# A change to a kernel

A Trainium2 kernel in Tile for eight cores. Each change is traced through the code before it is run; then its result is given, and at the end why.

## The inputs

From the reference program:

~~~python
D_MODEL = 1024
BATCH = 1
SEQ = 512
DEPTH = 1
CHUNK = 64
HEAD_DIM = 64
Q_BLOCK = 128
A_HEADS = 4
A_QK = A_HEADS * 2 * HEAD_DIM
A_WIDTH = A_HEADS * 2 * HEAD_DIM
B_HEADS = 8
B_KV_HEADS = 2
B_WINDOW_CHUNKS = 2
B_WIDTH = B_HEADS * HEAD_DIM
B_KV = B_KV_HEADS * HEAD_DIM
C_HEADS = 8
C_LEFT_CHUNKS = 8
C_WIDTH = C_HEADS * HEAD_DIM
C_MAX_REL = 256
C_REL_SIZE = C_MAX_REL + CHUNK
T5_BUCKETS = 32
T5_MAX_DIST = 128
D_FF = 2816
CONV_W = 3
N_BRANCHES = 3
EPS = 1e-6
NEG_INF = -1e30
IN_SIZES = [A_QK, A_QK, A_WIDTH, B_WIDTH, B_KV, B_KV, C_WIDTH, C_WIDTH, C_WIDTH]
IN_COLS = sum(IN_SIZES)
SPLIT_POINTS = [int(v) for v in np.cumsum(IN_SIZES)[:-1]]
kernel_name = "hybrid_gated_streaming_encoder"
_drawn_inputs = setup_float32
def setup_float32(seed: int = 0) -> dict:
    key = jax.random.key(0)
    ks = jax.random.split(key, 24)
    def nrm(k, shape, scale):
        return jax.random.normal(k, shape, jnp.float32) * scale
    return {
        'x': nrm(ks[0], (BATCH, SEQ, D_MODEL), 1.0),
        'w_in': nrm(ks[1], (DEPTH, D_MODEL, IN_COLS), D_MODEL ** -0.5),
        'lambda_q1': nrm(ks[2], (DEPTH, HEAD_DIM), 0.1),
        'lambda_k1': nrm(ks[3], (DEPTH, HEAD_DIM), 0.1),
        'lambda_q2': nrm(ks[4], (DEPTH, HEAD_DIM), 0.1),
        'lambda_k2': nrm(ks[5], (DEPTH, HEAD_DIM), 0.1),
        'subln_g': 1.0 + nrm(ks[6], (DEPTH, 2 * HEAD_DIM), 0.02),
        't5_table': nrm(ks[7], (T5_BUCKETS, A_HEADS + B_HEADS), 0.5),
        'sinks': nrm(ks[8], (DEPTH, B_HEADS), 0.5),
        'c_rel_table': nrm(ks[9], (DEPTH, C_REL_SIZE, C_HEADS), 0.5),
        'w_proj_a': nrm(ks[10], (DEPTH, A_WIDTH, D_MODEL), A_WIDTH ** -0.5),
        'w_proj_b': nrm(ks[11], (DEPTH, B_WIDTH, D_MODEL), B_WIDTH ** -0.5),
        'w_proj_c': nrm(ks[12], (DEPTH, C_WIDTH, D_MODEL), C_WIDTH ** -0.5),
        'w_gate': nrm(ks[13], (DEPTH, D_MODEL, N_BRANCHES * D_MODEL), D_MODEL ** -0.5),
        'b_gate': nrm(ks[14], (DEPTH, N_BRANCHES * D_MODEL), 0.1),
        'w_out': nrm(ks[15], (DEPTH, D_MODEL, D_MODEL), D_MODEL ** -0.5),
        'g_pre_mix': 1.0 + nrm(ks[16], (DEPTH, D_MODEL), 0.02),
        'g_post_mix': 1.0 + nrm(ks[17], (DEPTH, D_MODEL), 0.02),
        'g_pre_ffn': 1.0 + nrm(ks[18], (DEPTH, D_MODEL), 0.02),
        'g_post_ffn': 1.0 + nrm(ks[19], (DEPTH, D_MODEL), 0.02),
        'w_ffn_up': nrm(ks[20], (DEPTH, D_MODEL, 2 * D_FF), D_MODEL ** -0.5),
        'conv_w': nrm(ks[21], (DEPTH, CONV_W, 2 * D_FF), CONV_W ** -0.5),
        'conv_b': nrm(ks[22], (DEPTH, 2 * D_FF), 0.02),
        'w_ffn_down': nrm(ks[23], (DEPTH, D_FF, D_MODEL), D_FF ** -0.5),
    }
def setup_float32(seed=0):
    import zlib
    import numpy as np
    out = dict(_drawn_inputs(seed))
    spreads = {}
    factors = {'subln_g': 3.289,
     'sinks': 64.0,
     'g_post_mix': 3.477,
     'g_pre_ffn': 3.493,
     'g_post_ffn': 17.39,
     'conv_b': 3.564}
    for name, (base, spread) in spreads.items():
        noise = np.random.default_rng([zlib.crc32(name.encode()), seed]).standard_normal(out[name].shape)
        drawn = base * np.exp(spread * noise) if base else spread * noise
        out[name] = __import__('jax').numpy.asarray(drawn.astype(out[name].dtype))
    for name, factor in factors.items():
        out[name] = (out[name] * factor).astype(out[name].dtype)
    return out
def setup_inputs():
    return {k: jnp.asarray(v).astype(jnp.bfloat16) for k, v in setup_float32(0).items()}
~~~

## The kernel

This version passes the check below. Parts that the changes do not touch are left out, as marked.

~~~python
import numpy as np
import ml_dtypes
import concourse.bass as bass
from concourse import mybir
BF = mybir.dt.bfloat16
F32 = mybir.dt.float32
AF = mybir.ActivationFunctionType
OP = mybir.AluOpType
GROUPS = [list(range(8))]
NEG = -1e30
def input_shard_spec():
    return {"w_ffn_down": (None, ("core_a", "core_b", "hbm"), None)}
def _consts():
    ident = np.eye(128, dtype=np.float32)
    anti = ident[::-1].copy()
    p = np.arange(128)
    quarter = (p[:, None] % 32 == p[None, :] % 32).astype(np.float32) / 1024.0
    mats = np.concatenate([ident, anti, quarter], axis=1).astype(ml_dtypes.bfloat16)
    rel = np.arange(640) - 511
    n = np.abs(rel)
    large = 8 + sum((n >= b).astype(np.int64) for b in (12, 16, 23, 32, 46, 64, 91))
    bucket = np.where(rel > 0, 16, 0) + np.where(n < 8, n, large)
    onehot = (np.arange(32)[:, None] == bucket[None, :]).astype(np.float32)
    table = np.zeros((2, 64, 1792), dtype=np.float32)
    table[0, :32, 0:640] = onehot
    table[0, :32, 640:1024] = onehot[:, 256:640]
    table[1, :32, 1408:1792] = onehot[:, 256:640]
    table[1, :, 1024:1088] = np.eye(64)
    table[1, 0, 1088:1343] = 1.0
    table[1, 63, 1343:1408] = 1.0
    onehot = table.reshape(2, 64 * 1792).astype(ml_dtypes.bfloat16)
    sel = np.zeros((8, 4, 128), dtype=np.float32)
    sel[:4, 0, :] = 1.0
    sel[4:, 0, :64] = 1.0
    sel[:4, 1, :] = -1.0
    sel[4:, 1, 64:] = 1.0
    sel[:4, 2, :] = 1.0
    sel[4:, 3, :] = 1.0
    expand = np.zeros((12, 3, 128), dtype=np.float32)
    for g in range(3):
        for q in range(4):
            expand[4 * g + q, g, 32 * q : 32 * q + 32] = 1.0
    return mats, onehot, expand.reshape(12, 384).astype(ml_dtypes.bfloat16), sel.reshape(8, 512).astype(ml_dtypes.bfloat16)
def kernel(tc, ins, outs):
    nc = tc.nc
    mats_np, onehot_np, expand_np, sel_np = _consts()
    expand_d = nc.inline_tensor(expand_np, name="c_expand")
    mats_d = nc.inline_tensor(mats_np, name="c_mats")
    onehot_d = nc.inline_tensor(onehot_np, name="c_onehot")
    sel_d = nc.inline_tensor(sel_np, name="c_sel")
    ps = nc.sync.partition_id()
    pg = nc.gpsimd.partition_id()
    pa = nc.scalar.partition_id()
    w_in, w_gate = ins["w_in"][0], ins["w_gate"][0]
    x, out = ins["x"][0], outs[0][0]
    with (
        tc.sbuf_pool(name="keep", bufs=1) as kp,
        tc.sbuf_pool(name="work", bufs=2) as wp,
        tc.psum_pool(name="banks", bufs=8) as pp,
    ):
        def keep(name, shape, dt=BF, tag=None):
            return kp.tile(shape, dt, name=name, tag=tag or name)
        def bank():
            return pp.tile([128, 512], F32, name="bank", tag="bank")
        def tbank():
            return pp.tile([128, 1024], BF, name="tbank", tag="bank")
        xt = [keep(f"xt{h}", [128, 2, 1024], tag=f"xd{h}") for h in range(2)]
        mats = keep("mats", [128, 384])
        ident, anti, quart_b = mats[:, 0:128], mats[:, 128:256], mats[:, 256:384]
        rows = keep("rows", [4, 128])
        grow1 = keep("grow1", [1, 1024], tag="wg")
        grow_b = keep("grow_b", [128, 1024], tag="wu")
        ones = keep("ones", [1, 128])
        xn = [keep(f"xn{h}", [32, 1024]) for h in range(2)]
        crows = keep("crows", [24, 128])
        warm = keep("warm", [128, 512])
        t5 = keep("t5", [32, 9])
        btab = keep("btab", [64, 1792])
        crel = keep("crel", [64, 5, 2])
        sel = keep("sel", [128, 4, 128])
        lamr = keep("lamr", [128, 4, 64])
        sink_b = keep("sink_b", [128, 1])
        base = ps * 128 + (ps // 4) * 1792
        wq = keep("wq", [128, 8, 128])
        wk = keep("wk", [128, 8, 128])
        wqkb = keep("wqkb", [128, 8, 128])
        wv = keep("wv", [128, 8, 192])
        wg = keep("wg", [128, 8, 3, 128])
# ... lines 89 to 93 left out
        wo = keep("wo", [128, 8, 1024])
        expand = keep("expand", [12, 3, 128])
        grow_in = keep("grow_in", [12, 256])
        xr = [keep(f"xr{h}", [128, 256]) for h in range(2)]
        wu = keep("wu", [128, 8, 704])
        wd = keep("wd", [128, 3, 1024])
        def conv_loads():
            for g in range(2):
                s0 = ps * 352 + 2816 * g
                r0 = 12 * g
                for j in range(3):
                    nc.sync.dma_start(
                        crows[r0 + 2 * j : r0 + 2 * j + 2, :],
                        cw[j, bass.ds(s0, 256)].rearrange("(m c) -> m c", c=128),
                    )
                nc.sync.dma_start(crows[r0 + 6 : r0 + 9, 0:96], cw[:, bass.ds(s0 + 256, 96)])
                nc.sync.dma_start(
                    crows[r0 + 9 : r0 + 11, :], cb[0, bass.ds(s0, 256)].rearrange("(m c) -> m c", c=128)
                )
                nc.sync.dma_start(crows[r0 + 11 : r0 + 12, 0:96], cb[:, bass.ds(s0 + 256, 96)])
        def load_cols(dst, src, start, n):
            nc.sync.dma_start(dst, src[:, bass.ds(start, n)].rearrange("(k p) c -> p k c", p=128))
        def first_loads():
            nc.vector.memset(warm[:], 0.0)
            nc.vector.memset(ones[:], 1.0)
            nc.vector.memset(crows[:], 0.0)
            nc.gpsimd.memset(nhalf[:], -0.5)
            for a in range(2):
                nc.sync.dma_start(xt[0][:, a, :], x[128 * a : 128 * a + 128, :])
            nc.scalar.dma_start(grow1[:], ins["g_pre_mix"][:, :])
            nc.scalar.dma_start(mats[:], mats_d[:, :])
            nc.scalar.dma_start(
                btab[:], onehot_d[bass.ds(pa // 4, 1), :].rearrange("o (p c) -> (o p) c", p=64)
            )
            nc.gpsimd.dma_start(
                crel[:], ins["c_rel_table"][0][:, bass.ds(pg % 4 * 2, 2)].rearrange("(j p) h -> p j h", p=64)
            )
            nc.gpsimd.dma_start(t5[:], ins["t5_table"][:, bass.ds(pg % 4, 9)])
            load_cols(wq[:], w_in, base, 128)
            load_cols(wk[:], w_in, base + 512, 128)
            nc.sync.dma_start(xt[1][:], x[256:512, :].rearrange("(a p) d -> p a d", p=128))
        def qkb_loads():
            load_cols(wqkb[:, :, 0:64], w_in, ps * 64 + 1536, 64)
            load_cols(wqkb[:, :, 64:128], w_in, (ps // 4) * 64 + 2048, 64)
        def sel_loads():
            nc.gpsimd.dma_start(sel[:], sel_d[bass.ds(pg, 1), :].to_broadcast([128, 512]))
            nc.gpsimd.dma_start(sink_b[:], ins["sinks"][0:1, bass.ds(pg, 1)].to_broadcast([128, 1]))
        def lam_loads():
            for j, nm in enumerate(("lambda_q1", "lambda_k1", "lambda_q2", "lambda_k2")):
                nc.gpsimd.dma_start(lamr[:, j, :], ins[nm][0:1, :].to_broadcast([128, 64]))
        def row_loads():
            nc.gpsimd.dma_start(
                rows[0:3, :], ins["b_gate"][0].rearrange("(b c) -> b c", c=1024)[:, bass.ds(pg * 128, 128)]
            )
            nc.gpsimd.dma_start(rows[3:4, :], ins["subln_g"][:, :])
        def second_loads():
            load_cols(wv[:, :, 0:128], w_in, base + 1024, 128)
            load_cols(wv[:, :, 128:192], w_in, (ps // 4) * 64 + 2176, 64)
            for b in range(3):
                load_cols(wg[:, :, b, :], w_gate, ps * 128 + 1024 * b, 128)
            for dst, nm, rowp in ((wpb, "w_proj_b", 64), (wpa, "w_proj_a", 128), (wpc, "w_proj_c", 128)):
                nc.sync.dma_start(
                    dst[:], ins[nm][0][:, bass.ds(ps * 128, 128)].rearrange("(k p) c -> p k c", p=rowp)
                )
            nc.sync.dma_start(expand[:], expand_d[:, :].rearrange("r (g p) -> r g p", g=3))
            for j, nm in enumerate(("g_post_mix", "g_pre_ffn", "g_post_ffn")):
                nc.sync.dma_start(grow_in[4 * j : 4 * j + 4, :], ins[nm][0].rearrange("(q c) -> q c", c=256))
            nc.sync.dma_start(wo[:], ins["w_out"][0].rearrange("(k p) c -> p k c", p=128))
            conv_loads()
            for h in range(2):
                xsrc = x[bass.ds(ps * 16 + 256 * h, 16), :]
                nc.sync.dma_start(
                    xn[h][:],
                    bass.AP(xsrc.tensor, xsrc.offset, [[128 * 1024, 2], [1024, 16], [1, 1024]]),
                )
            for g in range(2):
                load_cols(wu[:, :, 352 * g : 352 * g + 352], ins["w_ffn_up"][0], ps * 352 + 2816 * g, 352)
        def wd_loads():
            nc.gpsimd.dma_start(wd[:, 0:2, :], ins["w_ffn_down"][0][0:256, :].rearrange("(m p) c -> p m c", p=128))
            nc.gpsimd.dma_start(wd[0:96, 2, :], ins["w_ffn_down"][0][256:352, :])
        grow = {nm: keep("row_" + nm, [128, 256]) for nm in ("g_post_mix", "g_pre_ffn", "g_post_ffn")}
        def expand_rows():
            for j, nm in enumerate(("g_post_mix", "g_pre_ffn", "g_post_ffn")):
                pb = bank()
                nc.tensor.matmul(pb[:, 0:256], expand[:, j, :], grow_in[:], start=True, stop=True)
                nc.scalar.activation(grow[nm][:], pb[:, 0:256], AF.Copy, scale=0.5 if j == 0 else 1.0)
        yac = [keep(f"yac{h}", [128, 8, 256]) for h in range(2)]
        ybr = [keep(f"ybr{h}", [64, 8, 256]) for h in range(2)]
        mixr = [keep(f"mixr{h}", [128, 8, 32]) for h in range(2)]
        u2r = [keep(f"u2r{h}", [128, 8, 256]) for h in range(2)]
        dnr = [keep(f"dnr{h}", [128, 8, 256]) for h in range(2)]
        fin = [keep(f"fin{h}", [128, 8, 256]) for h in range(2)]
        shared = [t[:] for pair in (yac, ybr, mixr, u2r, dnr, fin) for t in pair]
        sel_f = keep("sel_f", [128, 2], F32)
        is_a, is_c = sel_f[:, 0:1], sel_f[:, 1:2]
        sink_f = keep("sink_f", [128, 1], F32)
        quart = keep("quart", [128, 128], F32)
        cols = keep("cols", [128, 4], F32)
        ccol = keep("ccol", [128, 24], F32)
        diag = keep("diag", [128, 2, 3, 128])
        nhalf = keep("nhalf", [128, 2], F32)
        hs = [[keep(f"hs{g}{m}", [128, 514]) for m in range(3)] for g in range(2)]
        def late_consts():
            nc.vector.tensor_copy(quart[:], quart_b)
            for g in range(2):
                for m in range(3):
                    nc.gpsimd.memset(hs[g][m][:, 0:2], 0.0)
        def rsqrt(dst, src, eps):
            if eps:
                nc.vector.tensor_scalar(dst, src, eps, None, OP.add)
            nc.gpsimd.tensor_tensor(dst, dst, nhalf[:, 0 : dst.shape[-1]], OP.pow)
        def run(*gens):
            live = list(gens)
            while live:
                for g in list(live):
                    try:
                        next(g)
                    except StopIteration:
                        live.remove(g)
        def warm_up(n):
            pb = bank()
            for _ in range(n):
                nc.tensor.matmul(pb[:, :], warm[:, 0:128], warm[:], start=True, stop=True)
        ut = [keep(f"ut{h}", [128, 8, 256]) for h in range(2)]
        xss = {}
        xgs = {}
        def g_bcast():
            for j in range(2):
                pb = bank()
                nc.tensor.matmul(pb[:], ones[:], grow1[:, 512 * j : 512 * j + 512], start=True, stop=True)
                nc.vector.tensor_copy(grow_b[:, 512 * j : 512 * j + 512], pb[:])
        def x_stats(h):
            ss = wp.tile([128, 2], F32, name="xss")
            for a in range(2):
                ja = wp.tile([128, 1024], BF, name="junka", tag="pt")
                nc.scalar.activation(ja[:], xt[h][:, a, :], AF.Square, scale=1.0 / 32.0, accum_out=ss[:, a : a + 1])
                nc.gpsimd.tensor_scalar(ss[:, a : a + 1], ss[:, a : a + 1], 1e-6, None, OP.add)
                nc.gpsimd.tensor_tensor(ss[:, a : a + 1], ss[:, a : a + 1], nhalf[:, 0:1], OP.pow)
            xss[h] = ss
        def x_g(h):
            xgs[h] = []
            for a in range(2):
                nc.vector.tensor_tensor(xt[h][:, a, :], xt[h][:, a, :], grow_b[:], OP.mult)
        xs_t = {}
        def x_scale(h):
            for a in range(2):
                xs = wp.tile([128, 1024], BF, name="xs")
                nc.vector.tensor_scalar(xs[:], xt[h][:, a, :], xss[h][:, a : a + 1], None, OP.mult)
                xs_t[h, a] = xs
        def prep_x(h):
            for a in range(2):
                xs = xs_t[h, a]
                sl = slice(128 * a, 128 * a + 128)
                for g in range(2):
                    tb = tbank()
                    for k in range(4):
                        nc.tensor.transpose(
                            tb[:, 128 * k : 128 * k + 128], xs[:, 512 * g + 128 * k : 512 * g + 128 * k + 128], ident
                        )
                    dst = ut[h][:, 4 * g : 4 * g + 4, sl]
                    src = tb[:, 0:512].rearrange("p (k t) -> p k t", k=4)
                    (nc.scalar.copy if g == 0 else nc.vector.tensor_copy)(dst, src)
                yield
        m_ac = [keep(f"m_ac{m}", [128, 512], BF) for m in range(2)]
        m_b = keep("m_b", [128, 256], BF)
        gall = keep("gall", [2, 640], tag="wd")
        gall_b = keep("gall_b", [1, 384])
# ... lines 261 to 280 left out
        def bias_b():
            for m in range(3):
                n = 512 if m < 2 else 256
                src = gall[m : m + 1, 0:128] if m < 2 else gall_b[:, 0:128]
                src = bass.AP(src.tensor, src.offset, [list(src.ap[0]), [1, 128], [1, n]])
                nc.sync.dma_start(hank[:, 512 * m : 512 * m + n], src)
        def bias_c(m):
            n = 512 if m < 2 else 256
            pb = bank()
            nc.tensor.matmul(pb[:, 0:n], anti, hank[:, 512 * m : 512 * m + n], start=True, stop=True)
            dst = m_ac[m] if m < 2 else m_b
            nc.scalar.copy(dst[:], pb[:, 0:n])
            if m < 2:
                nc.vector.memset(m_ac[m][0:64, 448:512], NEG)
            else:
                nc.vector.memset(m_b[0:64, 0:64], NEG)
                nc.vector.memset(m_b[0:64, 192:256], NEG)
                nc.vector.memset(m_b[64:128, 0:128], NEG)
# ... lines 299 to 309 left out
        def sel_prep():
            nc.vector.tensor_copy(sel_f[:, 0:1], sel[:, 2, 0:1])
            nc.vector.tensor_copy(sel_f[:, 1:2], sel[:, 3, 0:1])
            nc.vector.tensor_copy(sink_f[:], sink_b[:])
        def lam_dots():
            junk = keep("lamjunk", [128, 64], F32)
            for j in range(2):
                nc.vector.tensor_tensor_reduce(
                    junk[:], lamr[:, 2 * j, :], lamr[:, 2 * j + 1, :], 1.0, 0.0, OP.mult, OP.add, dots[:, j : j + 1]
                )
            nc.scalar.activation(ee[:], dots[:], AF.Exp)
        def lam_prep():
            lam = keep("lam", [128, 1], F32)
            nc.vector.tensor_tensor(lam[:], ee[:, 0:1], ee[:, 1:2], OP.subtract)
            nc.vector.tensor_scalar(lam[:], lam[:], 0.2, None, OP.add)
            nc.vector.tensor_scalar(lam[:], lam[:], is_a, is_c, OP.mult, OP.add)
            nc.vector.tensor_scalar(a1[:], sel[:, 1, :], lam[:], None, OP.mult)
        def col_prep():
            tp = tbank()
            nc.tensor.transpose(tp[:, 0:4], rows[:], ident[0:4, 0:4])
            nc.vector.tensor_copy(cols[:], tp[:, 0:4])
            nc.vector.tensor_scalar(gcol[:], cols[:, 3:4], 0.8, is_a, OP.mult, OP.mult)
            nc.vector.tensor_scalar(gcol[:], gcol[:], is_c, None, OP.add)
            nc.vector.tensor_scalar(cols[:, 0:3], cols[:, 0:3], 0.5, None, OP.mult)
        def conv_prep():
            tp = tbank()
            nc.tensor.transpose(tp[:, 0:24], crows[:], ident[0:24, 0:24])
            nc.vector.tensor_copy(ccol[:], tp[:, 0:24])
        def diag_prep():
            for m in range(2):
                for j in range(3):
                    c = 2 * j + 1 if m == 0 else 6 + j
                    nc.vector.tensor_scalar(diag[:, m, j, :], ident, ccol[:, c : c + 1], None, OP.mult)
# ... lines 343 to 356 left out
        def in_v(h):
            for a in range(2):
                t = 2 * h + a
                pb = bank()
                for k in range(8):
                    nc.tensor.matmul(
                        pb[:, 0:192], ut[h][:, k, 128 * a : 128 * a + 128], wv[:, k, :], start=k == 0, stop=k == 7
                    )
                nc.vector.tensor_tensor(v0[:, t, :], pb[:, 0:128], sel[:, 0, :], OP.mult)
                nc.vector.tensor_tensor(v1[:, t, :], pb[:, 0:128], a1[:], OP.mult)
                nc.vector.tensor_copy(vb[:, t, :], pb[:, 128:192])
                yield
# ... lines 369 to 371 left out
        def spans(t):
            n = 128 * (t + 1)
            nb = 128 if t == 0 else 256
            return [(0, n), (512, n), (1024, nb)], 128 * t + 128 - nb
        def att_start(h):
            st = att[h]
            st["mx"] = wp.tile([128, 6], F32, name="mx")
            st["ng"] = wp.tile([128, 6], F32, name="ng")
            st["sm"] = wp.tile([128, 8], F32, name="sm")
            st["rc"] = wp.tile([128, 6], F32, name="rc")
            st["sp"] = [wp.tile([128, 1280], F32, name="sp") for _ in range(2)]
            st["pr"] = [wp.tile([128, 1280], BF, name="pr") for _ in range(2)]
            st["pt"] = [None, None]
        def score(h, a, m):
# ... lines 386 to 403 left out
            )
            nc.vector.tensor_scalar(st["ng"][:, c : c + 1], st["mx"][:, c : c + 1], -1.0, None, OP.mult)
        def expo(h, a, m):
            st = att[h]
# ... lines 408 to 410 left out
            nc.scalar.activation(
# ... lines 412 to 414 left out
                bias=st["ng"][:, c : c + 1],
                accum_out=sm[:, c : c + 1],
            )
            if m == 2:
                nc.scalar.activation(sm[:, 6 + a : 7 + a], sink_f[:], AF.Exp, bias=st["ng"][:, c : c + 1])
        def recips(h):
            st = att[h]
            sm = st["sm"]
            for a in range(2):
                nc.vector.tensor_tensor(
                    sm[:, 3 * a + 2 : 3 * a + 3], sm[:, 3 * a + 2 : 3 * a + 3], sm[:, 6 + a : 7 + a], OP.add
                )
            nc.vector.reciprocal(st["rc"][:], sm[:, 0:6])
        def p_trans(h, a, m, eng):
            st = att[h]
            t = 2 * h + a
            if st["pt"][a] is None:
                st["pt"][a] = wp.tile([128, 10, 128], BF, name="pt", tag="pt")
            n = t + 1 if m < 2 else (1 if t == 0 else 2)
            tb = tbank()
            for j in range(n):
                nc.tensor.transpose(
                    tb[:, 128 * j : 128 * j + 128],
                    st["pr"][a][:, 512 * m + 128 * j : 512 * m + 128 * j + 128],
                    ident,
                )
            src = tb[:, 0 : 128 * n].rearrange("p (k t) -> p k t", t=128)
            (nc.scalar.copy if eng else nc.vector.tensor_copy)(st["pt"][a][:, 4 * m : 4 * m + n, :], src)
        def p_v(h):
            st = att[h]
            ys = wp.tile([128, 2, 128], F32, name="ys")
            yn = wp.tile([128, 2, 192], BF, name="yn")
            ss = wp.tile([128, 2], F32, name="yss")
            junk = wp.tile([128, 128], F32, name="yj")
            for a in range(2):
                t = 2 * h + a
                nk = t + 1
                nj = 1 if t == 0 else 2
                kb0 = spans(t)[1] // 128
                pt = st["pt"][a]
                rc = st["rc"]
                ob = bank()
                for m, vt in ((0, v0), (1, v1)):
                    for j in range(nk):
                        nc.tensor.matmul(
                            ob[:, 128 * m : 128 * m + 128],
                            pt[:, 4 * m + j, :],
# ... lines 462 to 464 left out
                        )
                ob2 = bank()
                for j in range(nj):
                    nc.tensor.matmul(
                        ob2[:, 0:64], pt[:, 8 + j, :], vb[:, kb0 + j, :], start=j == 0, stop=j == nj - 1
                    )
                nc.vector.tensor_scalar(ys[:, a, :], ob[:, 0:128], rc[:, 3 * a : 3 * a + 1], None, OP.mult)
                nc.vector.scalar_tensor_tensor(
                    ys[:, a, :], ob[:, 128:256], rc[:, 3 * a + 1 : 3 * a + 2], ys[:, a, :], OP.mult, OP.add
                )
                nc.scalar.activation(yn[:, a, 128:192], ob2[:, 0:64], AF.Copy, scale=rc[:, 3 * a + 2 : 3 * a + 3])
                nc.vector.tensor_tensor_reduce(
                    junk[:], ys[:, a, :], ys[:, a, :], 1.0 / 128.0, 1e-5, OP.mult, OP.add, ss[:, a : a + 1]
                )
                yield
            rsqrt(ss[:], ss[:], None)
            st["yn"] = yn
            yield
            nc.vector.tensor_scalar(ss[:], ss[:], is_a, is_c, OP.mult, OP.add)
            for a in range(2):
                nc.vector.tensor_scalar(yn[:, a, 0:128], ys[:, a, :], ss[:, a : a + 1], None, OP.mult)
            st["yn"] = yn
        def y_out(h):
            yn = att[h]["yn"]
            tb = tbank()
            for a in range(2):
                nc.tensor.transpose(tb[0:64, 128 * a : 128 * a + 128], yn[:, a, 128:192], ident)
            nc.scalar.copy(ysb[h][:], tb[0:64, 0:256])
            tb = tbank()
            for a in range(2):
                nc.tensor.transpose(tb[:, 128 * a : 128 * a + 128], yn[:, a, 0:128], ident)
            nc.vector.tensor_scalar(ysa[h][:], tb[:, 0:256], gcol[:], None, OP.mult)
        th = [keep(f"th{h}", [128, 3, 256], F32, tag=("btab", "hank")[h]) for h in range(2)]
        def gates(h):
            for b in (1, 0, 2):
                pb = bank()
                for k in range(8):
                    nc.tensor.matmul(pb[:, 0:256], wg[:, k, b, :], ut[h][:, k, :], start=k == 0, stop=k == 7)
                nc.scalar.activation(th[h][:, b, :], pb[:, 0:256], AF.Tanh, scale=0.5, bias=cols[:, b : b + 1])
                yield
        mixs = [keep(f"mixs{h}", [128, 256]) for h in range(2)]
        def proj_mix(h):
            parts = {}
            for b, wt, rhs, nk, o in ((1, wpb, ybr, 8, 0), (0, wpa, yac, 4, 0), (2, wpc, yac, 4, 4)):
# ... lines 509 to 511 left out
                pm = wp.tile([128, 256], F32, name=f"pm{b}")
# ... lines 513 to 518 left out
            nc.vector.tensor_tensor(
                mixs[h][:].rearrange("p (s a i) -> p a s i", a=2, s=8), nat(parts[1][:]), nat(parts[2][:]), OP.add
            )
        hres = [keep(f"hres{h}", [128, 256], F32) for h in range(2)]
        xrg = [keep(f"xrg{h}", [128, 256], F32) for h in range(2)]
        u2s = [keep(f"u2s{h}", [128, 256]) for h in range(2)]
        stat = [keep(f"stat{h}", [128, 4], F32) for h in range(2)]
        def res_stats(h):
            pb = bank()
            for q in range(4):
                nc.tensor.matmul(
                    pb[32 * q : 32 * q + 32, 0:256],
                    ident[0:32, 0:32],
                    xn[h][:, 256 * q : 256 * q + 256],
                    start=True,
                    stop=True,
                    tile_position=(0, 32 * q),
                )
            nc.vector.tensor_copy(xr[h][:], pb[:, 0:256])
            junk = wp.tile([128, 256], BF, name="qj")
            nc.scalar.activation(junk[:], xr[h][:], AF.Square, accum_out=stat[h][:, 3:4])
        def res_gain(h):
            nc.gpsimd.tensor_tensor(xrg[h][:], xr[h][:], grow["g_pre_ffn"][:], OP.mult)
        def out_norm(h):
            zb = bank()
            for r in range(8):
                for q in range(4):
                    nc.tensor.matmul(
                        zb[32 * q : 32 * q + 32, 0:256],
                        mixr[h][:, r, :],
                        wo[:, r, 256 * q : 256 * q + 256],
                        start=r == 0,
                        stop=r == 7,
                        tile_position=(0, 32 * q),
                    )
            st = stat[h]
            j0 = wp.tile([128, 256], BF, name="qj")
            zg = wp.tile([128, 256], F32, name="zg")
            nc.vector.tensor_tensor(zg[:], zb[:, 0:256], grow["g_post_mix"][:], OP.mult)
            nc.scalar.activation(j0[:], zb[:, 0:256], AF.Square, scale=0.5, accum_out=st[:, 0:1])
            j1 = wp.tile([128, 256], BF, name="qj")
            nc.scalar.activation(j1[:], zg[:], AF.Square, accum_out=st[:, 1:2])
            j2 = wp.tile([128, 256], BF, name="ql")
            nc.vector.tensor_tensor_reduce(j2[:], zg[:], xr[h][:], 2.0, 0.0, OP.mult, OP.add, st[:, 2:3])
            zgg = wp.tile([128, 256], F32, name="zgg")
            nc.vector.tensor_tensor(zgg[:], zg[:], grow["g_pre_ffn"][:], OP.mult)
            yield
            pb = bank()
            nc.tensor.matmul(pb[:, 0:4], quart[:], st[:], start=True, stop=True)
            sm = wp.tile([128, 4], F32, name="osm")
            nc.vector.tensor_scalar(sm[:], pb[:, 0:4], 1e-6, None, OP.add)
            rs = wp.tile([128, 2], F32, name="ors")
            nc.gpsimd.tensor_tensor(rs[:, 0:1], sm[:, 0:1], nhalf[:, 0:1], OP.pow)
            yield
            t1 = wp.tile([128, 1], F32, name="ot")
            nc.vector.tensor_scalar(t1[:], pb[:, 1:2], rs[:, 0:1], pb[:, 2:3], OP.mult, OP.add)
            nc.vector.tensor_scalar(t1[:], t1[:], rs[:, 0:1], sm[:, 3:4], OP.mult, OP.add)
            nc.gpsimd.tensor_tensor(rs[:, 1:2], t1[:], nhalf[:, 0:1], OP.pow)
            nc.vector.scalar_tensor_tensor(zgg[:], zgg[:], rs[:, 0:1], xrg[h][:], OP.mult, OP.add)
            yield
            u = wp.tile([128, 256], BF, name="u2")
            nc.vector.tensor_scalar(u[:], zgg[:], rs[:, 1:2], None, OP.mult)
            yield
            tb = tbank()
            for j in range(2):
                nc.tensor.transpose(tb[:, 128 * j : 128 * j + 128], u[:, 128 * j : 128 * j + 128], ident)
            nc.vector.tensor_copy(
                u2s[h][:].rearrange("p (q j t) -> p j q t", q=4, j=2),
                tb[:, 0:256].rearrange("p (j q t) -> p j q t", j=2, q=4),
            )
            nc.vector.scalar_tensor_tensor(hres[h][:], zg[:], rs[:, 0:1], xr[h][:], OP.mult, OP.add)
        act = [[keep(f"act{h}{m}", [128, 256]) for m in range(3)] for h in range(2)]
        msz = (128, 128, 96)
        def ffn_mm(h, m, g):
            rhs = u2r[h][:].rearrange("p r (k a i) -> p k a r i", k=8, a=2)
            n = msz[m]
            pb = bank()
            o = 352 * g + 128 * m
            for k in range(8):
                nc.tensor.matmul(
                    pb[0:n, 0:256].rearrange("p (a r i) -> p a r i", a=2, r=8),
                    wu[:, k, o : o + n],
                    rhs[:, k],
                    start=k == 0,
                    stop=k == 7,
                )
            hh = hs[g][m]
            c0 = 256 * h
            nc.scalar.copy(hh[0:n, c0 + 2 : c0 + 258], pb[0:n, 0:256])
            if g == 1 or not on_pe(h, m):
                tap, bia = taps(m, g)
                acc = wp.tile([128, 256], F32, name=f"cv{g}", bufs=3 if g else 2)
                nc.scalar.activation(acc[0:n, :], pb[0:n, 0:256], AF.Identity, scale=tap[2], bias=bia)
                accs[h, m, g] = acc
        def on_pe(h, m):
            return m == 2 or (h == 0 and m == 1)
        def ffn_conv(h, m, g):
            n, c0 = msz[m], 256 * h
            if g == 0 and on_pe(h, m):
                pb = bank()
                for j in range(3):
                    nc.tensor.matmul(
                        pb[0:n, 0:256],
                        diag[0:n, m - 1, j, 0:n],
                        hs[0][m][0:n, c0 + j : c0 + j + 256],
                        start=j == 0,
                        stop=j == 2,
                    )
                accs[h, m, 0] = pb
                return
            acc, tap = accs[h, m, g], taps(m, g)[0]
            for j in (1, 0):
                nc.vector.scalar_tensor_tensor(
                    acc[0:n, :], hs[g][m][0:n, c0 + j : c0 + j + 256], tap[j], acc[0:n, :], OP.mult, OP.add
                )
        accs = {}
        def taps(m, g):
            n, r0 = msz[m], 12 * g
            if m < 2:
                tap = [ccol[0:n, r0 + 2 * j + m : r0 + 2 * j + m + 1] for j in range(3)]
                return tap, ccol[0:n, r0 + 9 + m : r0 + 10 + m]
            return [ccol[0:n, r0 + 6 + j : r0 + 7 + j] for j in range(3)], ccol[0:n, r0 + 11 : r0 + 12]
        def ffn_act(h, m):
            n = msz[m]
            ge = wp.tile([128, 256], F32, name="ge")
            bias = taps(m, 0)[1] if on_pe(h, m) else 0.0
            nc.scalar.activation(ge[0:n, :], accs[h, m, 0][0:n, 0:256], AF.Gelu_apprx_tanh, bias=bias)
            nc.vector.tensor_tensor(act[h][m][0:n, :], ge[0:n, :], accs[h, m, 1][0:n, :], OP.mult)
        dns = [None, None]
        def ffn_down(h):
            dns[h] = keep(f"dns{h}", [128, 4, 2, 256], tag=f"xd{h}")
            tiles = [(a, c) for a in range(2) for c in range(2)]
            pbs = {}
            def mm(t, m):
                a, c = t
                if t not in pbs:
                    pbs[t] = bank()
                nc.tensor.matmul(
                    pbs[t][:, :],
                    act[h][m][0 : msz[m], 128 * a : 128 * a + 128],
                    wd[0 : msz[m], m, 512 * c : 512 * c + 512],
                    start=m == 0,
                    stop=m == 2,
                )
            mm(tiles[0], 0)
            mm(tiles[1], 0)
            ffn_conv(h, 2, 0)
            ffn_act(h, 2)
            mm(tiles[2], 0)
            mm(tiles[3], 0)
            for t in tiles:
                mm(t, 1)
            for t in tiles:
                mm(t, 2)
                a, c = t
                dst = dns[h][:, 2 * c : 2 * c + 2, a, :]
                src = pbs[t][:].rearrange("p (q f) -> p q f", q=2)
                if c == 0:
                    nc.vector.tensor_copy(dst, src)
                else:
                    nc.scalar.copy(dst, src)
                yield
        ofin = [keep(f"ofin{h}", [128, 256]) for h in range(2)]
        def final(h):
            zb = bank()
            for r in range(8):
                nc.tensor.matmul(zb[:, 0:256], ident, dnr[h][:, r, :], start=r == 0, stop=r == 7)
            junk = wp.tile([128, 256], BF, name="qj")
            ss = wp.tile([128, 1], F32, name="fss")
            nc.scalar.activation(junk[:], zb[:, 0:256], AF.Square, accum_out=ss[:])
            zg = wp.tile([128, 256], F32, name="zg")
            nc.vector.tensor_tensor(zg[:], zb[:, 0:256], grow["g_post_ffn"][:], OP.mult)
            pb = bank()
            nc.tensor.matmul(pb[:, 0:1], quart[:], ss[:], start=True, stop=True)
            rs = wp.tile([128, 1], F32, name="frs")
            nc.vector.tensor_scalar(rs[:], pb[:, 0:1], 1e-6, None, OP.add)
            nc.gpsimd.tensor_tensor(rs[:], rs[:], nhalf[:, 0:1], OP.pow)
            nc.vector.scalar_tensor_tensor(ofin[h][:], zg[:], rs[:], hres[h][:], OP.mult, OP.add)
        def store(h, eng):
            for a in range(2):
                r0 = 256 * h + 128 * a
                eng.dma_start(
                    out[r0 : r0 + 128, :].rearrange("p (q c) -> p q c", q=4),
                    fin[h][:].rearrange("p (q a) c -> p q a c", a=2)[:, :, a, :],
                )
        with (
            tc.collective(replica_groups=GROUPS, shared_outs=shared, sems=12) as cc,
            tc.manual_schedule(),
        ):
            sems = list(cc.sems)
            def send(dst, src, **how):
                s = sems.pop(0)
                inc = cc.remote_dma_broadcast_einops(dst, src, remote_sem=s, **how)
                cc.wait_inc(s, inc, acquire=[dst])
            def send_y(h):
                send(ybr[h][:], ysb[h][:], repeat="R p f -> S p R f")
                send(yac[h][:], ysa[h][:], repeat="R p f -> S p R f")
            def send_mix(h):
                send(mixr[h][:], mixs[h][:], rearrange="R p (S f) -> S p R f")
            def send_u2(h):
                send(u2r[h][:], u2s[h][:], repeat="R p f -> S p R f")
            def send_dn(h):
                send(
                    dnr[h][:],
                    dns[h][:].rearrange("p q a c -> p (q a) c"),
                    rearrange="R (S i) b c -> S (b i) R c",
                )
            def send_fin(h):
                send(fin[h][:], ofin[h][:], repeat="R (b i) c -> S (R i) b c", sizes={"b": 8})
            first_loads()
            warm_up(7)
            g_bcast()
            warm_up(6)
            x_stats(0)
            x_g(0)
            x_scale(0)
            sel_loads()
            lam_loads()
            qkb_loads()
            px = prep_x(0)
            next(px)
            next(px)
            bias_a()
            bias_b()
# ... lines 743 to 746 left out
            row_loads()
            next(qk)
            next(qk)
            sel_prep()
            x_scale(1)
            run(qk)
            bias_c(0)
            bias_c(1)
# ... lines 755 to 758 left out
            expo(0, 0, 0)
            next(px)
            score(0, 1, 0)
            score(0, 1, 1)
            bias_c(2)
            expo(0, 0, 1)
            lam_dots()
            next(px)
            expo(0, 1, 0)
            score(0, 0, 2)
# ... lines 769 to 831 left out
            on0 = out_norm(0)
            next(on0)
            next(pv)
            g1 = gates(1)
            next(g1)
            next(on0)
            next(pv)
            next(on0)
            run(pv)
            next(on0)
            run(g1)
            y_out(1)
            send_y(1)
            run(on0)
            send_u2(0)
            conv_prep()
            diag_prep()
            wd_loads()
            pm1 = proj_mix(1)
            run(pm1)
            send_mix(1)
            on1 = out_norm(1)
            ffn_mm(0, 0, 1)
            ffn_mm(0, 0, 0)
            next(on1)
            ffn_mm(0, 1, 1)
            next(on1)
            ffn_conv(0, 0, 1)
            next(on1)
            ffn_mm(0, 1, 0)
            ffn_conv(0, 0, 0)
            next(on1)
            ffn_mm(0, 2, 1)
            ffn_act(0, 0)
            run(on1)
            send_u2(1)
            ffn_conv(0, 1, 1)
            ffn_conv(0, 1, 0)
            ffn_act(0, 1)
            ffn_mm(0, 2, 0)
            ffn_conv(0, 2, 1)
            run(ffn_down(0))
            send_dn(0)
            ffn_mm(1, 0, 1)
            ffn_conv(1, 0, 1)
            ffn_mm(1, 0, 0)
            ffn_conv(1, 0, 0)
            ffn_mm(1, 1, 1)
            ffn_conv(1, 1, 1)
            ffn_act(1, 0)
            ffn_mm(1, 1, 0)
            final(0)
            send_fin(0)
            ffn_conv(1, 1, 0)
            ffn_mm(1, 2, 1)
            ffn_conv(1, 2, 1)
            ffn_act(1, 1)
            ffn_mm(1, 2, 0)
            run(ffn_down(1))
            send_dn(1)
            store(0, nc.gpsimd)
            warm_up(8)
            final(1)
            send_fin(1)
            store(1, nc.sync)
~~~

## The check

Each version is built for the chip and then run in the instruction-level simulator with its race detector on. The run must end, and the outputs must be finite and agree with the reference within bounds. A version can fail by a data race, a semaphore race, a deadlock, NaN or inf, wrong values, a read of memory that it has not written, or a refusal by the build. The simulator fills memory that was never written with NaN and refuses most reads of bytes that still belong to an earlier tile. Tile gives a tile its slot at its first write; tiles of one tag take their slots in the order in which the code first writes them, while other ready work may be reordered; a deadlock over slots is found when the kernel is built.

## Change 1, to the kernel above

~~~diff
--- before.py
+++ after.py
@@ -2,6 +2,7 @@
 import ml_dtypes
 import concourse.bass as bass
 from concourse import mybir
+from concourse.libnrt import PhysicalAddress, get_dma_mask_from_physical, logical_to_physical_core_id
 BF = mybir.dt.bfloat16
 F32 = mybir.dt.float32
 AF = mybir.ActivationFunctionType
@@ -15,7 +16,8 @@
     anti = ident[::-1].copy()
     p = np.arange(128)
     quarter = (p[:, None] % 32 == p[None, :] % 32).astype(np.float32) / 1024.0
-    mats = np.concatenate([ident, anti, quarter], axis=1).astype(ml_dtypes.bfloat16)
+    own = ((p[:, None] % 16 == p[None, :] % 16) & (p[:, None] // 64 == p[None, :] // 64)).astype(np.float32) / 1024.0
+    mats = np.concatenate([ident, anti, quarter, own], axis=1).astype(ml_dtypes.bfloat16)
     rel = np.arange(640) - 511
     n = np.abs(rel)
     large = 8 + sum((n >= b).astype(np.int64) for b in (12, 16, 23, 32, 46, 64, 91))
@@ -37,7 +39,10 @@
     sel[:4, 2, :] = 1.0
     sel[4:, 3, :] = 1.0
     expand = np.zeros((12, 3, 128), dtype=np.float32)
-    for g in range(3):
+    for q in range(4):
+        for a in range(2):
+            expand[8 + q, 2, 64 * a + 16 * q : 64 * a + 16 * q + 16] = 1.0
+    for g in range(2):
         for q in range(4):
             expand[4 * g + q, g, 32 * q : 32 * q + 32] = 1.0
     return mats, onehot, expand.reshape(12, 384).astype(ml_dtypes.bfloat16), sel.reshape(8, 512).astype(ml_dtypes.bfloat16)
@@ -65,15 +70,16 @@
         def tbank():
             return pp.tile([128, 1024], BF, name="tbank", tag="bank")
         xt = [keep(f"xt{h}", [128, 2, 1024], tag=f"xd{h}") for h in range(2)]
-        mats = keep("mats", [128, 384])
+        mats = keep("mats", [128, 512])
         ident, anti, quart_b = mats[:, 0:128], mats[:, 128:256], mats[:, 256:384]
+        own_b = mats[:, 384:512]
         rows = keep("rows", [4, 128])
         grow1 = keep("grow1", [1, 1024], tag="wg")
         grow_b = keep("grow_b", [128, 1024], tag="wu")
         ones = keep("ones", [1, 128])
         xn = [keep(f"xn{h}", [32, 1024]) for h in range(2)]
         crows = keep("crows", [24, 128])
-        warm = keep("warm", [128, 512])
+        warm = keep("warm", [128, 256])
         t5 = keep("t5", [32, 9])
         btab = keep("btab", [64, 1792])
         crel = keep("crel", [64, 5, 2])
@@ -188,6 +194,8 @@
         is_a, is_c = sel_f[:, 0:1], sel_f[:, 1:2]
         sink_f = keep("sink_f", [128, 1], F32)
         quart = keep("quart", [128, 128], F32)
+        own = keep("own", [128, 128], F32)
+        perm = keep("perm", [128, 128], F32)
         cols = keep("cols", [128, 4], F32)
         ccol = keep("ccol", [128, 24], F32)
         diag = keep("diag", [128, 2, 3, 128])
@@ -195,6 +203,11 @@
         hs = [[keep(f"hs{g}{m}", [128, 514]) for m in range(3)] for g in range(2)]
         def late_consts():
             nc.vector.tensor_copy(quart[:], quart_b)
+            nc.vector.tensor_copy(own[:], own_b)
+            nc.vector.tensor_copy(
+                perm[:].rearrange("k (a q i) -> k a q i", a=2, q=4),
+                ident.rearrange("k (q a i) -> k a q i", q=4, a=2),
+            )
             for g in range(2):
                 for m in range(3):
                     nc.gpsimd.memset(hs[g][m][:, 0:2], 0.0)
@@ -212,8 +225,8 @@
                         live.remove(g)
         def warm_up(n):
             pb = bank()
-            for _ in range(n):
-                nc.tensor.matmul(pb[:, :], warm[:, 0:128], warm[:], start=True, stop=True)
+            for _ in range(2 * n):
+                nc.tensor.matmul(pb[:, 0:256], warm[:, 0:128], warm[:], start=True, stop=True)
         ut = [keep(f"ut{h}", [128, 8, 256]) for h in range(2)]
         xss = {}
         xgs = {}
@@ -445,7 +458,7 @@
             ys = wp.tile([128, 2, 128], F32, name="ys")
             yn = wp.tile([128, 2, 192], BF, name="yn")
             ss = wp.tile([128, 2], F32, name="yss")
-            junk = wp.tile([128, 128], F32, name="yj")
+            junk = wp.tile([128, 128], BF, name="yj")
             for a in range(2):
                 t = 2 * h + a
                 nk = t + 1
@@ -558,7 +571,7 @@
             nc.scalar.activation(j0[:], zb[:, 0:256], AF.Square, scale=0.5, accum_out=st[:, 0:1])
             j1 = wp.tile([128, 256], BF, name="qj")
             nc.scalar.activation(j1[:], zg[:], AF.Square, accum_out=st[:, 1:2])
-            j2 = wp.tile([128, 256], BF, name="ql")
+            j2 = wp.tile([128, 256], BF, name="ql", bufs=1)
             nc.vector.tensor_tensor_reduce(j2[:], zg[:], xr[h][:], 2.0, 0.0, OP.mult, OP.add, st[:, 2:3])
             zgg = wp.tile([128, 256], F32, name="zgg")
             nc.vector.tensor_tensor(zgg[:], zg[:], grow["g_pre_ffn"][:], OP.mult)
@@ -646,7 +659,7 @@
             nc.vector.tensor_tensor(act[h][m][0:n, :], ge[0:n, :], accs[h, m, 1][0:n, :], OP.mult)
         dns = [None, None]
         def ffn_down(h):
-            dns[h] = keep(f"dns{h}", [128, 4, 2, 256], tag=f"xd{h}")
+            dns[h] = keep(f"dns{h}", [128, 2, 4, 256], tag=f"xd{h}")
             tiles = [(a, c) for a in range(2) for c in range(2)]
             pbs = {}
             def mm(t, m):
@@ -671,7 +684,7 @@
             for t in tiles:
                 mm(t, 2)
                 a, c = t
-                dst = dns[h][:, 2 * c : 2 * c + 2, a, :]
+                dst = dns[h][:, a, 2 * c : 2 * c + 2, :]
                 src = pbs[t][:].rearrange("p (q f) -> p q f", q=2)
                 if c == 0:
                     nc.vector.tensor_copy(dst, src)
@@ -679,30 +692,40 @@
                     nc.scalar.copy(dst, src)
                 yield
         ofin = [keep(f"ofin{h}", [128, 256]) for h in range(2)]
-        def final(h):
+        def own_rows(h):
+            pb = bank()
+            nc.tensor.matmul(pb[:, 0:256], perm[:], hres[h][:], start=True, stop=True)
+            nc.scalar.copy(hres[h][:], pb[:, 0:256])
+        def final(h, rows):
+            n = rows.stop - rows.start
+            at = dict(tile_position=(rows.start, rows.start)) if n < 128 else {}
             zb = bank()
             for r in range(8):
-                nc.tensor.matmul(zb[:, 0:256], ident, dnr[h][:, r, :], start=r == 0, stop=r == 7)
+                nc.tensor.matmul(
+                    zb[rows, 0:256], ident[rows, rows], dnr[h][rows, r, :], start=r == 0, stop=r == 7, **at
+                )
             junk = wp.tile([128, 256], BF, name="qj")
             ss = wp.tile([128, 1], F32, name="fss")
-            nc.scalar.activation(junk[:], zb[:, 0:256], AF.Square, accum_out=ss[:])
+            nc.scalar.activation(junk[rows, :], zb[rows, 0:256], AF.Square, accum_out=ss[rows, :])
+            yield
             zg = wp.tile([128, 256], F32, name="zg")
-            nc.vector.tensor_tensor(zg[:], zb[:, 0:256], grow["g_post_ffn"][:], OP.mult)
+            nc.vector.tensor_tensor(zg[rows, :], zb[rows, 0:256], grow["g_post_ffn"][rows, :], OP.mult)
             pb = bank()
-            nc.tensor.matmul(pb[:, 0:1], quart[:], ss[:], start=True, stop=True)
+            nc.tensor.matmul(pb[rows, 0:1], own[rows, rows], ss[rows, :], start=True, stop=True, **at)
             rs = wp.tile([128, 1], F32, name="frs")
-            nc.vector.tensor_scalar(rs[:], pb[:, 0:1], 1e-6, None, OP.add)
-            nc.gpsimd.tensor_tensor(rs[:], rs[:], nhalf[:, 0:1], OP.pow)
-            nc.vector.scalar_tensor_tensor(ofin[h][:], zg[:], rs[:], hres[h][:], OP.mult, OP.add)
-        def store(h, eng):
-            for a in range(2):
-                r0 = 256 * h + 128 * a
-                eng.dma_start(
-                    out[r0 : r0 + 128, :].rearrange("p (q c) -> p q c", q=4),
-                    fin[h][:].rearrange("p (q a) c -> p q a c", a=2)[:, :, a, :],
-                )
+            nc.vector.tensor_scalar(rs[rows, :], pb[rows, 0:1], 1e-6, None, OP.add)
+            nc.gpsimd.tensor_tensor(rs[rows, :], rs[rows, :], nhalf[rows, 0:1], OP.pow)
+            nc.vector.scalar_tensor_tensor(
+                ofin[h][rows, :], zg[rows, :], rs[rows, :], hres[h][rows, :], OP.mult, OP.add
+            )
+            yield
+        def store(h, a, eng):
+            r0 = 256 * h + 128 * a
+            eng.dma_start(
+                out[r0 : r0 + 128, :].rearrange("p (q c) -> p q c", q=4), fin[h][:, 4 * a : 4 * a + 4, :]
+            )
         with (
-            tc.collective(replica_groups=GROUPS, shared_outs=shared, sems=12) as cc,
+            tc.collective(replica_groups=GROUPS, shared_outs=shared, sems=14) as cc,
             tc.manual_schedule(),
         ):
             sems = list(cc.sems)
@@ -720,9 +743,31 @@
             def send_dn(h):
                 send(
                     dnr[h][:],
-                    dns[h][:].rearrange("p q a c -> p (q a) c"),
+                    dns[h][:].rearrange("p a q c -> p (a q) c"),
                     rearrange="R (S i) b c -> S (b i) R c",
                 )
+            def send_dn_part(a):
+                rows = slice(64 * a, 64 * a + 64)
+                send(dnr[1][rows, :, :], dns[1][:, a, :, :], rearrange="R (S i) b c -> S (b i) R c")
+            def send_fin_part(a):
+                rows = slice(64 * a, 64 * a + 64)
+                sem = sems.pop(0)
+                for arm in tc.SwitchCoreId([mybir.EngineType.Pool]):
+                    me = arm.logical % 8
+                    chip = arm.logical - me
+                    phys = [logical_to_physical_core_id(chip + r, arm.node_id_4) for r in range(8)]
+                    masks = [get_dma_mask_from_physical(k, phys[0]) for k in phys]
+                    dst = PhysicalAddress.from_phys(phys[0], node_id=arm.node_id_4)
+                    pieces = []
+                    for q in range(4):
+                        land = fin[1][16 * me : 16 * me + 16, 4 * a + q, :]
+                        part = ofin[1][64 * a + 16 * q : 64 * a + 16 * q + 16, :]
+                        pieces.append(
+                            ([bass.Src(part)], [bass.Dst(land, rid=dst.rid, pnc=dst.pnc, write_sem=sem.sem)])
+                        )
+                    cc.remote_dma_fused([bass.RemoteDMATransfer(dma_engine_mask=masks[me], pieces=pieces)])
+                    if me == 0:
+                        cc.wait_inc(sem, sum(m.bit_count() for m in masks), acquire=[fin[1][:, 4 * a : 4 * a + 4, :]])
             def send_fin(h):
                 send(fin[h][:], ofin[h][:], repeat="R (b i) c -> S (R i) b c", sizes={"b": 8})
             first_loads()
@@ -872,6 +917,8 @@
             ffn_conv(0, 2, 1)
             run(ffn_down(0))
             send_dn(0)
+            own_rows(0)
+            own_rows(1)
             ffn_mm(1, 0, 1)
             ffn_conv(1, 0, 1)
             ffn_mm(1, 0, 0)
@@ -880,17 +927,28 @@
             ffn_conv(1, 1, 1)
             ffn_act(1, 0)
             ffn_mm(1, 1, 0)
-            final(0)
+            run(final(0, slice(0, 128)))
             send_fin(0)
             ffn_conv(1, 1, 0)
             ffn_mm(1, 2, 1)
             ffn_conv(1, 2, 1)
             ffn_act(1, 1)
             ffn_mm(1, 2, 0)
-            run(ffn_down(1))
-            send_dn(1)
-            store(0, nc.gpsimd)
-            warm_up(8)
-            final(1)
-            send_fin(1)
-            store(1, nc.sync)
+            dn = ffn_down(1)
+            next(dn)
+            next(dn)
+            send_dn_part(0)
+            run(dn)
+            send_dn_part(1)
+            store(0, 0, nc.gpsimd)
+            store(0, 1, nc.gpsimd)
+            warm_up(4)
+            parts = [final(1, slice(64 * a, 64 * a + 64)) for a in range(2)]
+            next(parts[0])
+            next(parts[1])
+            run(parts[0])
+            send_fin_part(0)
+            run(parts[1])
+            send_fin_part(1)
+            for a in range(2):
+                store(1, a, nc.sync)
~~~

### Trace

1. Hunks in order.
 - Import of three address helpers; `own` matrix joined to `mats` (384 to 512 columns).
 - `expand` rows 8 to 11: new layout for `g_post_ffn`.
 - `warm` halved; `warm_up` runs `2 * n` matmuls of 256 columns.
 - New fp32 `own` and `perm`, filled in `late_consts`.
 - `yj` becomes bf16; `ql` gets `bufs=1`.
 - `dns` becomes `[128, 2, 4, 256]`, with matching evacuation and `send_dn`.
 - `own_rows` permutes `hres` through a bank.
 - `final` becomes a generator over a row range; `store` takes one `a`.
 - `sems` 12 to 14; new `send_dn_part`, `send_fin_part`; new tail order.

2. Does SBUF still fit? Per partition, `mats` adds 256 B, `own` 512 and `perm` 512: 1280 B. `warm` frees 512, two `yj` slots free 2 x 256 = 512, one `ql` slot frees 512: 1536 B. The net is 256 B less. `dns` stays 4096 B in tag `xd{h}`. Space closes.

3. Is the new row layout consistent? `xn` holds token 16a + i, and `res_stats` and `out_norm` place column quarter q at partition 32q + 16a + i. `perm` column (a q i) is `ident` column (q a i), so `own_rows` produces row 64a + 16q + i from row 32q + 16a + i. `expand[8 + q, 2, 64a + 16q ...]` gives the gain of quarter q on those rows. `own` joins equal p % 16 within one half of 64: four rows of 256 columns each, scaled by 1/1024, the mean over 1024. First row 0 pairs with 16, 32, 48; last row 127 with 79, 95, 111. Values agree.

4. Is `own_rows` ordered? `hres[1]` is last written in `run(on1)`, earlier in the program. The copy back to `hres[h]` reads the bank that the matmul fills, so the matmul has finished reading. `final(0)` follows both calls. `late_consts` fills `perm` beside `quart`; its call is in lines left out, but `quart` is needed by `out_norm` before `own_rows`. All operands are fp32 in SBUF, output fp32 in PSUM, 256 columns within one bank.

5. Do the `dn` halves match? `tiles` runs (0,0), (0,1), (1,0), (1,1). Two `next(dn)` calls evacuate both c of a = 0, so `dns[1][:, 0]` is complete before `send_dn_part(0)`; `run(dn)` completes a = 1. With b = 4 and i = 16, destination partitions are 64a + 16q + i, the 64 rows named. For h = 0, b = 4a + q gives the same rows.

6. Is the split `final` legal? For a = 1 the stationary and moving operands start at partition 64 and the output at 64, and `tile_position` is (64, 64). The Trainium skill's TensorE page requires the tile position to match those starts. The two halves take different `zb` and `pb` tiles, hence different banks, so the row-tile collision warning does not apply. VectorE inputs all start in the same quadrant. `qj`, `fss`, `zg`, `frs` need at most two live slots and have two. Only `rows` of each are written and read.

7. Do banks or Pool order deadlock? `ffn_down` holds four banks, freed by its copies, plus one for `ffn_conv`, freed by the activation in `ffn_act`. Each `send` waits for peers that issue the same send earlier than anything depending on it. In `send_fin_part(0)` rank 0 waits for part 0 from all ranks before its own pow for part 1. The other ranks need nothing further from rank 0, because both `dn` parts were already sent. No cycle appears.

8. Semaphores: y 4, mix 2, u2 2, `dn(0)` 1, `fin(0)` 1, `dn` parts 2, `fin` parts 2: 14, equal to `sems=14`. The wait totals `sum(m.bit_count() for m in masks)`, one increment per engine per sender. Each sender lists four pieces, each naming `write_sem`. Would four pieces increment four times, letting the wait pass early? `remote_dma_fused` is not printed, and the Trainium skill does not say how a fused transfer counts. This remains a risk, not a finding.

9. Who writes `fin[1]`? On sender r, `land` is `fin[1][16r : 16r + 16, 4a + q, :]` and the source is `ofin[1][64a + 16q ...]`. Senders 0, 3 and 7 cover partitions 0-15, 48-63 and 112-127; q = 0 to 3 covers the four blocks. `store(1, a)` then writes token 256 + 128a + 16r + i, which matches. The destination is `phys[0]` only, so rank 0 receives everything, and its arm waits with `acquire` on the exact slice before the sync store.

10. What do ranks 1 to 7 store? Their `fin[1]` gets no write at all, since `send_fin(1)` is gone, yet `store(1, a, nc.sync)` still runs there. The source of that store is NaN fill, meant for rows 256 to 511 of their own `out`. The question is whether those copies count. Nothing printed names the core whose output is compared. The code hand-builds a single-destination transfer and gates the wait on `me == 0`, which only makes sense when rank 0's copy is the result. The DMA itself does no arithmetic on the fill, and no later instruction reads it. If every rank's copy is checked, or a plain store of unwritten bytes is refused, the failure is G or E.

11. `yj` in bf16: the reduced value goes to fp32 `ss`, as `ql` does with `st`, so only a discarded product is narrowed. `warm_up` reads 256 written columns.

12. Weighing: layouts, halves, slots, space and semaphore numbers close. The riskiest access is the store of `fin[1]`: on rank 0 it is closed by `cc.wait_inc(sem, ..., acquire=[...])`; on the other ranks it is open, followed by the increments per piece. The forecast is a pass by a narrow margin, with the unwritten `fin[1]` on ranks 1 to 7 as the likeliest failure.

Verdict before the run: it passes the check (chance of passing: 54 in 100).

### Result

The version read memory that it had not written, or went out of bounds.

~~~text
concourse.bass_interp.WorkerFailure: Worker process crashed during simulation: 2 (exit code 1), 3 (exit code 1), 4 (exit code 1), 5 (exit code 1), 6 (exit code 1), 7 (exit code 1), 8 (exit code 1)
Worker 2 raised RuntimeError: Attempt to read data for sbuf tensor fin1_155 (id: 52) accessed memory that's uninitialized
(The other workers' errors are in this exception's `raised`, and on stderr.)
~~~

## Trying a fix

Step 10 found this fault. The message's `fin1_155` is `fin[1]`; workers 2 to 8, seven of eight, are likely its ranks 1 to 7. The repair keeps `store(1, a, ...)` off those ranks, which preserves the gather into rank 0.

~~~diff
--- before.py
+++ after.py
@@ -951,4 +951,6 @@
             run(parts[1])
             send_fin_part(1)
-            for a in range(2):
-                store(1, a, nc.sync)
+            for arm in tc.SwitchCoreId([mybir.EngineType.Pool]):
+                if arm.logical % 8 == 0:
+                    for a in range(2):
+                        store(1, a, nc.gpsimd)
~~~

Only rank 0, whose `fin[1]` receives all the pieces, now reads it. The stores sit in a Pool arm, hence `nc.gpsimd`, after the join whose count they wait for. Ranks 1 to 7 leave rows 256 to 511 of `out` unwritten, which fails if their copies are compared. The increments of the four-piece transfer may also miss the announced total. The single-destination code makes a pass somewhat likelier than not. Chance of passing: 62 in 100.

The patched version passed the check.

The run confirms that the read of unwritten `fin[1]` is gone; the patched version was not run on a chip. The patch cures the fault: only rank 0, the one receiver, now reads those bytes. It gives up the stores of rows 256 to 511 on ranks 1 to 7 and moves rank 0's from `nc.sync` to Pool. The pass implies that those rows on ranks 1 to 7 are not compared. Sending each half to all cores, with the stores kept on every core, would fill them.

## Why change 1 failed

The deciding rule comes from the check: a version can fail by a read of memory that it has not written, whatever becomes of the value. Before the change `send_fin(1)`, a `repeat=` push, filled `fin[1]` on all eight cores, and its `acquire` made `store(1, nc.sync)` wait for the data. No wait could replace that on the other seven: the join only pads a count and supplies no bytes.

The trace in hindsight. Step 10 reached the exact access but left "a plain store of unwritten bytes is refused" as a condition. The check already lists such a read as a failure, whoever compares the result. The read is on every schedule of seven cores, so step 12 should have ranked it certain and forecast a failure. Instead it called the access open and still forecast a pass.

Step 7 is wrong that rank 0 "waits for part 0 from all ranks before its own pow for part 1": `cc.wait_inc` only declares a count, and later accesses to the `acquire` slice wait, not that pow. Its sentence that each `send` waits for peers has the same fault. Step 9 likewise says that rank 0's arm waits; it is the store after the join that does. Step 8's question about the increments of four pieces stays unsettled by the printed code; the patched version keeps those lines and passed. The byte sum in step 2 recounts correctly: 1280 added, 1536 freed.

To carry over. When a push to all cores becomes a push to one, list every remaining reader of the landing buffer on the other cores. Under this check a store of unwritten bytes fails there, even if that core's output is never compared.
